# Attention over a 512-node binary tree, each node attending to its ancestors

A Trainium2 kernel in Tile, and a series of changes to it. Each change is traced through the code, then its result is given.

The 96 heads are taken in 12 groups of eight, and loop turn `i` computes the scores of pair `i`, one head on each partition half `a`, and the values of pair `i - 1`. GpSimd loads V of every group, and K and Q of later groups, as bf16 into three-slot `loads` tags, while group 0's K and Q come through fp32 staging tiles and `cast_first`. TensorE transposes keys and queries into PSUM, Vector evacuates them, and `scores1` and `scores2` add code products that push non-ancestors far below zero before ScalarE takes the exponential. `values` multiplies by V with a column of ones, and `norm` divides by the resulting sum before the stores. Tracked dependences and slot releases supply the waits between engines.

## The reference

~~~python
import numpy as np
def setup_inputs():
    batch, heads, seq, dim = 8, 12, 512, 64
    depth = int(np.log2(seq))
    return {
        "Q": np.random.randn(batch, heads, seq, dim).astype(np.float32),
        "K": np.random.randn(batch, heads, seq, dim).astype(np.float32),
        "V": np.random.randn(batch, heads, seq, dim).astype(np.float32),
    }
def reference(Q: np.ndarray, K: np.ndarray, V: np.ndarray) -> np.ndarray:
    batch, heads, seq, dim = Q.shape
    scale = 1.0 / np.sqrt(dim)
    mask = np.zeros((seq, seq))
    for i in range(seq):
        mask[i, i] = 1
        parent = i
        while parent > 0:
            parent = (parent - 1) // 2
            mask[i, parent] = 1
    scores = np.einsum('bhqd,bhkd->bhqk', Q, K) * scale
    scores = scores + (1 - mask) * (-1e9)
    weights = np.exp(scores - np.max(scores, axis=-1, keepdims=True))
    weights = weights / (np.sum(weights, axis=-1, keepdims=True) + 1e-10)
    return np.einsum('bhqk,bhkd->bhqd', weights, V).astype(np.float32)
import numpy as _np_drawn
_drawn = setup_inputs
def setup_inputs():
    _np_drawn.random.seed(105976188)
    return _drawn()
~~~

## The kernel

This version passes the check below.

~~~python
from contextlib import ExitStack
import numpy as np
import ml_dtypes
import concourse.bass as bass
import concourse.tile as tile
from concourse import bass_utils, mybir
from concourse._compat import with_exitstack
CODE = 2048.0
CODE_ROWS = 40
LOADED_ROWS = 48
NOUT = 10
BEHIND = 8
UNITS = (
    ("A", 3), ("B", 3), ("L", 3), ("L", 1), ("A", 0), ("B", 0),
    ("T", 3), ("T", 1), ("T", 0), ("T", 2),
    ("A", 1), ("B", 1), ("L", 0), ("L", 2), ("A", 2), ("B", 2),
)
ROWS = {"T": 0, "L": 32, "A": 64, "B": 96}
TOP = 6
TILE2 = (2, 10, 12, 0)
SELF = (2, 3, 2, 3)
ORDER = (2, 0, 3, 1)
PLACE = (1, 3, 0, 2)
KEY_SLOTS = ((3, 0), (1, 2))
def _nodes(u0):
    return np.concatenate(
        [4 * (ROWS[kind] + np.arange(32)) + t for kind, t in UNITS[u0:u0 + 4]]
    )
def _path(n):
    return [1.0 if c == "1" else -1.0 for c in bin(n + 1)[3:]]
def _mask_codes():
    k1 = np.zeros((64, 128), np.float32)
    q1 = np.zeros((64, 4, 4, 32), np.float32)
    k2 = np.zeros((64, 128), np.float32)
    q2 = np.zeros((64, 4, 4, 32), np.float32)
    def key(codes, row, bits, col, node):
        path = _path(node)
        assert len(path) <= bits
        codes[row:row + len(path), col] = np.array(path) * CODE
        codes[row + bits, col] = -len(path) * CODE
    def query(codes, row, bits, col, node):
        path = _path(node)[:bits]
        codes[(slice(row, row + len(path)),) + col] = path
        codes[(row + bits,) + col] = 1.0
    for c, node in enumerate(_nodes(TOP)):
        key(k1, 0, 7, c, node)
    for t in range(4):
        for c, node in enumerate(_nodes(TILE2[t])):
            key(k2, 10 * t, 9, c, node)
        for p in range(128):
            node = 4 * p + t
            col = (p % 4, PLACE[t], p // 4)
            query(q1, 0, 7, col, node)
            if p >= 32:
                query(q2, 10 * (SELF[t] if p < 64 else t), 9, col, node)
    return np.concatenate([k1, q1.reshape(64, -1), k2, q2.reshape(64, -1)], axis=1)
def _permutations():
    eye = np.eye(128, dtype=np.float32)
    blocks = []
    for block in (0, 1, 0, 2, 3):
        rows = [32 * h + 8 * block + c for c in range(8) for h in range(4)]
        blocks.append(eye[:, rows])
    return np.concatenate([eye] + blocks, axis=1)
@with_exitstack
def kernel_body(
    ctx: ExitStack,
    tc: tile.TileContext,
    Q: bass.AP,
    K: bass.AP,
    V: bass.AP,
    out: bass.AP,
):
    nc = tc.nc
    B, H, S, D = Q.shape
    P = nc.NUM_PARTITIONS
    assert S == 512 and D == 64 and P == 128 and (B * H) % 8 == 0
    scale = float(1.0 / np.sqrt(D))
    NH = B * H
    KB = 8
    GP = KB // 2
    NG = NH // KB
    NP = NG * GP
    fp32 = mybir.dt.float32
    bf16 = mybir.dt.bfloat16
    u32 = mybir.dt.uint32
    AF = mybir.ActivationFunctionType
    ALU = mybir.AluOpType
    Kc = K.rearrange("b h (p s) d -> (b h p) (s d)", s=16)
    Qc = Q.rearrange("b h (p s) d -> (b h p) (s d)", s=16)
    Vr = V.rearrange("b h (p t) d -> p (b h) (t d)", t=4)
    Or = out.rearrange("b h (p t) d -> p (b h) (t d)", t=4)
    perm_dram = nc.inline_tensor(_permutations().astype(ml_dtypes.bfloat16), name="tree_eye")
    code_dram = nc.inline_tensor(
        _mask_codes()[0:LOADED_ROWS].astype(ml_dtypes.bfloat16), name="tree_codes"
    )
    ctx.enter_context(tc.manual_schedule())
    consts = ctx.enter_context(tc.tile_pool(name="consts", bufs=1))
    loads = ctx.enter_context(tc.tile_pool(name="loads", bufs=3))
    work = ctx.enter_context(tc.tile_pool(name="work", bufs=2))
    etpool = ctx.enter_context(tc.tile_pool(name="etpool", bufs=3))
    small = ctx.enter_context(tc.tile_pool(name="small", bufs=4))
    opool = ctx.enter_context(tc.tile_pool(name="opool", bufs=NOUT))
    psS = ctx.enter_context(tc.tile_pool(name="psS", bufs=1, space=bass.MemoryType.PSUM))
    psT = ctx.enter_context(tc.tile_pool(name="psT", bufs=2, space=bass.MemoryType.PSUM))
    psO = ctx.enter_context(tc.tile_pool(name="psO", bufs=1, space=bass.MemoryType.PSUM))
    ptile = consts.tile([P, 288], bf16)
    codes = consts.tile([P, 1280], bf16)
    first = {name: opool.tile([P, 2, 16, D], fp32, name="of") for name in "KQ"}
    def first_load(eng, name, a):
        src = {"K": Kc, "Q": Qc}[name]
        return eng.dma_start(
            out=first[name][:, a, :, :].rearrange("p s d -> p (s d)"),
            in_=src[P * a:P * a + P, :],
        )
    first_load(nc.sync, "K", 0)
    first_load(nc.scalar, "K", 1)
    nc.sync.dma_start(out=ptile[:, :], in_=perm_dram.ap())
    first_load(nc.scalar, "Q", 1)
    first_load(nc.sync, "Q", 0)
    nc.sync.dma_start(out=codes[0:LOADED_ROWS, :], in_=code_dram.ap())
    eye = ptile[:, 0:128]
    def perm(start):
        return bass.AP(
            ptile.tensor, ptile[:, 128 + 32 * start:129 + 32 * start].offset,
            [list(ptile[:, :].ap[0]), [32 * (3 - start), 2], [1, 64]],
        )
    perms = (perm(1), perm(0))
    k1code = codes[:, 0:128]
    q1code = codes[:, 128:640]
    k2code = codes[:, 640:768]
    q2code = codes[:, 768:1280]
    idle = consts.tile([P, 512], bf16)
    nc.vector.memset(idle[:, :], 0.0)
    warm = small.tile([P, 1], fp32, name="warm")
    nc.vector.memset(warm[:, :], 0.0)
    nc.scalar.activation(out=warm[:, :], in_=warm[:, :], func=AF.Exp, scale=scale)
    NV = 3
    NE = 3
    vts, e2s = [], []
    for n in range(NE):
        e2_n = consts.tile([P, 2, 4, 128], bf16, name=f"e2_{n}")
        nc.vector.memset(e2_n[:, :, :, 0:32], 0.0)
        e2s.append(e2_n)
    for n in range(NV):
        vt_n = consts.tile([P, KB, 5, D + 2], bf16, name=f"vt{n}")
        nc.vector.memset(vt_n[:, :, :, D:D + 1], 1.0)
        vts.append(vt_n)
    ksts, qsts, vsts, kts, qts = {}, {}, {}, {}, {}
    pss, obs, ets, ofs = {}, {}, {}, {}
    def load_coarse(kept, name, src, g):
        kept[g] = loads.tile([P, 2, 16, D], bf16, name=name)
        rows = src[32 * KB * g:32 * KB * (g + 1), :]
        return nc.gpsimd.dma_start(
            out=kept[g][:, :, :, :].rearrange("p a s d -> p a (s d)"),
            in_=rows.rearrange("(a r) c -> r a c", a=2),
        )
    def load_k(g):
        return load_coarse(ksts, "kst", Kc, g)
    def load_q(g):
        return load_coarse(qsts, "qst", Qc, g)
    def load_v(g):
        vsts[g] = loads.tile([P, KB, 4, D], bf16, name="vst")
        return nc.gpsimd.dma_start(
            out=vsts[g][:, :, :, :].rearrange("p h t d -> p h (t d)"),
            in_=Vr[:, KB * g:KB * (g + 1), :],
        )
    def cast_first(copy, name, a):
        kept = {"K": ksts, "Q": qsts}[name]
        copy(out=kept[0][:, a, :, :], in_=first[name][:, a, :, :])
    def spread(copy, g, part):
        vt, vst = vts[g % NV][:, :, :, :].bitcast(u32), vsts[g][:, :, :, :].bitcast(u32)
        w = D // 2
        if part < 4:
            tile0, slot, step = ((1, 3, -3), (1, 1, 1), (2, 0, 3), (2, 2, -1))[part]
            src = vst[32:64, :, slot, :]
            src = bass.AP(
                src.tensor, src.offset, [list(src.ap[0]), list(src.ap[1]), [step * w, 2], [1, w]]
            )
            dst = vt[32 * part:32 * part + 32, :, tile0:tile0 + 3:2, 0:w]
        elif part < 6:
            r = part - 4
            src = vst[64:128, :, 1 - r:4 - r:2, :]
            dst = vt[64 * r:64 * r + 64, :, 2 - r:5 - r:2, 0:w]
        else:
            j = part - 6
            src = vst[0:32, :, UNITS[TOP + j][1], :]
            dst = vt[32 * j:32 * j + 32, :, 0, 0:w]
        return copy(out=dst, in_=src)
    def transpose(g, j):
        if j < 2:
            ps = psT.tile([P, 8, 8, 4, 4], bf16, name="pt")
            for b, t in enumerate(KEY_SLOTS[j]):
                for k in range(4):
                    for a in range(2):
                        half = slice(64 * a, 64 * a + 64)
                        nc.tensor.transpose(
                            out=ps[half, 4 * b:4 * b + 4, :, k, :].rearrange("p u c h -> p (u c) h"),
                            in_=ksts[g][:, a, 4 * k + t, :],
                            identity=perms[b],
                        )
        else:
            ps = psT.tile([P, 2, 4, 4, 32], bf16, name="pt")
            for kk in range(2):
                for t in range(4):
                    for a in range(2):
                        nc.tensor.transpose(
                            out=ps[64 * a:64 * a + 64, kk, :, PLACE[t], :],
                            in_=qsts[g][:, a, 4 * (2 * (j - 2) + kk) + t, :],
                            identity=eye,
                        )
        pss[g, j] = ps
    def evac(g, j):
        ps = pss.pop((g, j))
        if j < 2:
            if j == 0:
                kts[g] = work.tile([P, 16, 128], bf16, name="kt")
            src = ps[:, :, :, :, :].rearrange("p (x u) c k h -> p x u (c k h)", x=2)
            base = kts[g][:, :, :]
            def dst(first_unit, x, y):
                return bass.AP(
                    base.tensor, base[:, first_unit:first_unit + 1, :].offset,
                    [list(base.ap[0]), [128 * x, 2], [128 * y, 2], [1, 128]],
                )
            nc.vector.tensor_copy(out=dst((0, 10)[j], 4, 1), in_=src[:, :, 2:4, :])
            nc.vector.tensor_copy(out=dst((2, 3)[j], 6, 4), in_=src[:, :, 0:2, :])
        else:
            if j == 2:
                qts[g] = work.tile([P, 4, 4, 128], bf16, name="qt")
            nc.vector.tensor_copy(
                out=qts[g][:, 2 * (j - 2):2 * (j - 1), :, :].rearrange("p k h n -> p (k h n)"),
                in_=ps[:, :, :, :, :].rearrange("p k h t c -> p (k h t c)"),
            )
    def keys(i, a, u):
        g, x = divmod(i, GP)
        return kts[g][64 * a:64 * a + 64, :, :].rearrange("p u (j h) -> p (u j) h", h=4)[
            :, 32 * u:32 * u + 128, x
        ]
    def queries(i, a, lo, hi):
        g, x = divmod(i, GP)
        return qts[g][64 * a:64 * a + 64, :, x, lo // 4:hi // 4]
    def columns(whole, lo, hi):
        return whole.rearrange("p (k n) -> p k n", k=4)[:, :, lo // 4:hi // 4]
    def scores1(i):
        sp = psS.tile([P, 2, 512], fp32, name="s1")
        for a in range(2):
            rows = slice(64 * a, 64 * a + CODE_ROWS)
            nc.tensor.matmul(
                out=sp[:, a, :], lhsT=k1code[rows, :], rhs=q1code[rows, :], start=True, stop=False
            )
        for a in range(2):
            nc.tensor.matmul(
                out=columns(sp[:, a, :], 0, 512), lhsT=keys(i, a, TOP),
                rhs=queries(i, a, 0, 512), start=False, stop=True,
            )
        et = etpool.tile([P, 2, 4, 128], bf16, name="e1")
        nc.scalar.activation(
            out=et[:, :, :, :].rearrange("p a t (c k) -> p a (t c) k", k=4),
            in_=sp[:, :, :].rearrange("p a (k n) -> p a n k", k=4),
            func=AF.Exp, scale=scale,
        )
        ets[i] = et
    def scores2(i):
        sp = psS.tile([P, 2, 512], fp32, name="s2")
        for a in range(2):
            rows = slice(64 * a, 64 * a + CODE_ROWS)
            nc.tensor.matmul(
                out=columns(sp[:, a, :], 32, 512), lhsT=k2code[rows, :],
                rhs=columns(q2code[rows, :], 32, 512), start=True, stop=False,
            )
        for t, lo, hi in ((2, 32, 192), (0, 192, 256), (3, 288, 448), (1, 448, 512)):
            for a in range(2):
                nc.tensor.matmul(
                    out=columns(sp[:, a, :], lo, hi), lhsT=keys(i, a, TILE2[t]),
                    rhs=queries(i, a, lo, hi), start=False, stop=t == 1,
                )
        e2 = e2s[i % NE]
        src = sp[:, :, :].rearrange("p a (k t c) -> p a t c k", k=4, t=4)
        for a in range(2):
            nc.scalar.activation(
                out=e2[:, a, :, 32:128].rearrange("p t (c k) -> p t c k", k=4),
                in_=src[:, a, :, 8:32, :], func=AF.Exp, scale=scale,
            )
    def values(i):
        g, x = divmod(i, GP)
        if i < NP - 1:
            obs[i] = ob = psO.tile([P, 2, 512], fp32, name="ob")
        else:
            obs[i] = ob = psS.tile([P, 2, 512], fp32, name="s1")
        e1, e2, vt = ets.pop(i), e2s[i % NE], vts[g % NV]
        def product(e, a, t, tile_v, lo=0, hi=128, **flags):
            nc.tensor.matmul(
                out=ob[lo:hi, a, 65 * t:65 * t + 65],
                lhsT=e[:, a, PLACE[t], lo:hi],
                rhs=vt[:, GP * a + x, tile_v, 0:D + 1],
                **flags,
            )
        def halves(a):
            for t in (0, 1):
                product(e2, a, t, 1 + SELF[t], 0, 64, start=False, stop=t == 1)
                product(e2, a, t, 1 + t, 64, 128, start=False, stop=t == 1)
        for a in range(2):
            for t in range(4):
                product(e1, a, t, 0, start=t == 0, stop=False)
            for t in (2, 3):
                product(e2, a, t, 1 + t, start=False, stop=False)
            if i == NP - 1:
                halves(a)
        if i < NP - 1:
            for a in range(2):
                halves(a)
    def norm(i):
        g, x = divmod(i, GP)
        if x == 0:
            ofs[g] = opool.tile([P, 2, GP, 4, D], fp32, name="of")
        o4 = obs.pop(i)[:, :, 0:260].rearrange("p a (t c) -> p a t c", c=D + 1)
        rec = small.tile([P, 2, 4, 1], fp32, name="rec")
        for a, n in ((0, 2),) if i < NP - 1 else ((0, 1), (1, 1)):
            nc.vector.reciprocal(out=rec[:, a:a + n, :, :], in_=o4[:, a:a + n, :, D:D + 1])
            nc.vector.tensor_tensor(
                out=ofs[g][:, a:a + n, x, :, :],
                in0=o4[:, a:a + n, :, 0:D],
                in1=rec[:, a:a + n, :, :].to_broadcast([P, n, 4, D]),
                op=ALU.mult,
            )
    def store(eng, g, a):
        h = KB * g + GP * a
        return eng.dma_start(
            out=Or[:, h:h + GP, :],
            in_=ofs[g][:, a, :, :, :].rearrange("p h t d -> p h (t d)"),
        )
    def store_pair(eng, i, a=0, n=2):
        g, x = divmod(i, GP)
        h = KB * g + GP * a + x
        return eng.dma_start(
            out=Or[:, h:h + GP * (n - 1) + 1:GP, :],
            in_=ofs[g][:, a:a + n, x, :, :].rearrange("p h t d -> p h (t d)"),
        )
    def spread_all(copy, g, parts):
        for part in parts:
            spread(copy, g, part)
    def pool_program():
        yield -1, load_v, 0
        for g in (1, 2):
            yield -1, load_k, g
            yield -1, load_q, g
            yield -1, load_v, g
        yield 0, load_k, 3
        yield 0, load_q, 3
        yield -1, spread_pool, 0
        stored = 0
        for g in range(1, NG):
            yield 4 * g - 8, spread_pool, g
            if g + 2 < NG:
                yield 4 * g - 3, load_v, g + 2
            if g + 3 < NG:
                yield 4 * g - 3, load_k, g + 3
                yield 4 * g - 3, load_q, g + 3
            while stored < g + 3 - BEHIND:
                for a in range(2):
                    yield 4 * stored + 5, store, (stored, a)
                stored += 1
        for g in range(stored, NG - 1):
            for a in range(2):
                yield 4 * g + 5, store, (g, a)
        for x in range(3):
            yield NP - 3 + x, store_pair, NP - 4 + x
    POOL_PARTS = (6, 7, 8, 9, 4, 5, 3)
    VECTOR_PARTS = (0, 1, 2)
    def spread_pool(g):
        spread_all(nc.gpsimd.tensor_copy, g, POOL_PARTS if g else ())
    program = list(pool_program())
    def pool(i):
        while program and program[0][0] <= i:
            _, f, g = program.pop(0)
            if f is store:
                f(nc.gpsimd, *g)
            elif f is store_pair:
                f(nc.gpsimd, g)
            else:
                f(g)
    def spin(name, n):
        pool, tile_name = (psS, "s1") if name == "s1" else (psO, "ob")
        tile = pool.tile([P, 2, 512], fp32, name=tile_name)
        for _ in range(n):
            nc.tensor.matmul(
                out=tile[:, 0, :], lhsT=idle[:, 0:128], rhs=idle[:, :], start=True, stop=True
            )
    def turn_of(g, j):
        early = {1: (2, 2, 3, 3), 2: (5, 6, 6, 7), 3: (9, 10, 10, 11), 4: (12, 13, 13, 14)}
        return early[g][j] if g in early else 4 * (g - 1) + j - 1
    def spread_turns(g):
        return {0: (0, 0, 0), 1: (4, 4, 4)}.get(g, tuple(4 * g - 3 + n for n in range(3)))
    ksts[0] = loads.tile([P, 2, 16, D], bf16, name="kst")
    qsts[0] = loads.tile([P, 2, 16, D], bf16, name="qst")
    pool(-1)
    spin("s1", 12)
    cast_first(nc.vector.tensor_copy, "K", 0)
    cast_first(nc.scalar.copy, "K", 1)
    for j in range(2):
        transpose(0, j)
        evac(0, j)
    spin("s1", 7)
    nc.scalar.copy(out=codes[64:64 + CODE_ROWS, :], in_=codes[0:CODE_ROWS, :])
    cast_first(nc.scalar.copy, "Q", 1)
    cast_first(nc.vector.tensor_copy, "Q", 0)
    for j in range(2, 4):
        transpose(0, j)
        evac(0, j)
    spin("ob", 2)
    for i in range(NP + 1):
        if i < NP:
            scores1(i)
            scores2(i)
        steps = [(g, j) for g in range(1, NG) for j in range(4) if turn_of(g, j) == i]
        for n, (g, j) in enumerate(steps):
            transpose(g, j)
            evac(g, j)
            if n == 0 and i >= 1:
                values(i - 1)
                norm(i - 1)
        if not steps and i >= 1:
            values(i - 1)
            norm(i - 1)
        if i == 0:
            spread_all(nc.scalar.copy, 0, (4, 5))
            spread_all(nc.vector.tensor_copy, 0, (6, 7, 8, 9, 0, 1, 2, 3))
            spin("ob", 4)
        for g in range(1, NG):
            for part, turn in zip(VECTOR_PARTS, spread_turns(g)):
                if turn == i:
                    spread(nc.vector.tensor_copy, g, part)
        pool(i)
    assert not program
    store_pair(nc.sync, NP - 1, 0, 1)
    store_pair(nc.scalar, NP - 1, 1, 1)
_INS = ['Q', 'K', 'V']
_OUTS = [((8, 12, 512, 64), 'float32')]
def kernel(**inputs):
    import numpy as _np
    import concourse.bacc as _bacc
    import concourse.tile as _tile
    from concourse import mybir as _mybir
    from concourse.bass_utils import run_bass_kernel_spmd as _run
    nc = _bacc.Bacc("TRN2", target_bir_lowering=False, num_devices=1)
    arrays, args = {}, []
    for name in _INS:
        a = _np.ascontiguousarray(inputs[name])
        if a.dtype.kind in "iu":
            a = a.astype(_np.int64)
        arrays[f"in_{name}_dram"] = a
        args.append(nc.dram_tensor(f"in_{name}_dram", a.shape, _mybir.dt.from_np(a.dtype), kind="ExternalInput").ap())
    for i, (shape, dtype) in enumerate(_OUTS):
        dt = _mybir.dt.from_np(_np.dtype(dtype))
        args.append(nc.dram_tensor(f"out_{i}_dram", shape, dt, kind="ExternalOutput").ap())
    with _tile.TileContext(nc) as tc:
        kernel_body(tc, *args)
    r = _run(nc, [arrays], core_ids=[0])
    got = tuple(r.results[0][f"out_{i}_dram"] for i in range(len(_OUTS)))
    return got[0]
~~~

## The check

Each version is built for the chip and then run in the instruction-level simulator with its race detector on. The run must end, and the outputs must be finite and agree with the reference within bounds. A version can fail by a data race (a PSUM bank conflict among them), a semaphore race, a deadlock, NaN or inf, wrong values, a read of memory that it has not written, or a refusal by the build. The simulator fills memory that was never written with NaN and refuses most reads of bytes that still belong to an earlier tile. Tile gives a tile its slot at its first write; tiles of one tag take their slots in the order in which the code first writes them, while other ready work may be reordered; a deadlock over slots is found when the kernel is built.

## Change 1, to the kernel above

~~~diff
--- before.py
+++ after.py
@@ -166,6 +166,8 @@
         )
     def cast_first(copy, name, a):
         kept = {"K": ksts, "Q": qsts}[name]
+        if 0 not in kept:
+            kept[0] = loads.tile([P, 2, 16, D], bf16, name=name.lower() + "st")
         copy(out=kept[0][:, a, :, :], in_=first[name][:, a, :, :])
     def spread(copy, g, part):
         vt, vst = vts[g % NV][:, :, :, :].bitcast(u32), vsts[g][:, :, :, :].bitcast(u32)
@@ -390,8 +392,6 @@
         return early[g][j] if g in early else 4 * (g - 1) + j - 1
     def spread_turns(g):
         return {0: (0, 0, 0), 1: (4, 4, 4)}.get(g, tuple(4 * g - 3 + n for n in range(3)))
-    ksts[0] = loads.tile([P, 2, 16, D], bf16, name="kst")
-    qsts[0] = loads.tile([P, 2, 16, D], bf16, name="qst")
     pool(-1)
     spin("s1", 12)
     cast_first(nc.vector.tensor_copy, "K", 0)
~~~

The change drops the two up-front `loads.tile` calls for group 0 and lets `cast_first` create `ksts[0]` or `qsts[0]` when the entry is absent. Two things are to be checked: whether the tiles created in `cast_first` share the names `kst` and `qst` used by `load_coarse`, and whether group 0's tiles, first written after groups 1 and 2, still get a slot among `bufs=3` before group 3's loads.

`name.lower() + "st"` gives `kst` for "K" and `qst` for "Q", the strings that `load_k` and `load_q` hand to `load_coarse`. Pool `loads`, shape `[P, 2, 16, D]` and bf16 agree too. The first `cast_first` of each name creates the tile; the second finds key 0 in `kept` and writes the other index `a` of that same tile. Both halves thus lie in one tile of the shared tag when `transpose(0, j)` reads it.

`pool(-1)` stops at `yield 0, load_k, 3`, because 0 exceeds -1. By then groups 1 and 2 hold two of three `kst` slots and two of three `qst` slots. A slot is given at the first write, so the casts take the third of each, wherever the `loads.tile` call stands.

Group 3's loads are issued by `pool(0)`. They need group 0's slots back, whose readers are `transpose(0, 0)` to `transpose(0, 3)`, written before the loop. Those wait for sync and scalar DMAs, the casts and Vector's evacuations, none of which waits for group 3's loads, so they finish and the slots return.

Verdict: it passes the check.

Result: the version passed the check.

## Change 2, to the kernel above

~~~diff
--- before.py
+++ after.py
@@ -367,7 +367,7 @@
     POOL_PARTS = (6, 7, 8, 9, 4, 5, 3)
     VECTOR_PARTS = (0, 1, 2)
     def spread_pool(g):
-        spread_all(nc.gpsimd.tensor_copy, g, POOL_PARTS if g else ())
+        spread_all(nc.gpsimd.tensor_copy, g, POOL_PARTS if g else (6, 7, 8, 9))
     program = list(pool_program())
     def pool(i):
         while program and program[0][0] <= i:
~~~

The change makes `spread_pool` copy parts 6 to 9 of group 0 on GpSimd, while the Vector copies of those parts remain. Two things are to be checked: whether group 3's `load_k` and `load_q`, ahead of these copies in the Pool queue, get slots without needing PE work behind `values(0)`, and whether both writers put identical data in `vts[0]`, ordered before `values(0)` reads it.

In `pool(0)` the Pool queue carries `load_k` 3 and `load_q` 3, then the four new copies. Groups 1, 2 and 0 hold the three `kst` and three `qst` slots. Group 0's come free after `transpose(0, 0)` to `transpose(0, 3)`, which stand before the loop, while `values(0)` is written in turn 1. The loads therefore wait on no PE work from `values(0)` onward, and the copies behind them get their turn.

For parts 6 to 9, `spread` is called for both engines with the same `g` and `part`: source `vst[0:32, :, UNITS[TOP + j][1], :]`, with t of 3, 1, 0 and 2, and destination `vt[32 * j:32 * j + 32, :, 0, 0:w]`. Source and destination regions are equal, so the second write stores the words already there.

Vector's copies are traced first, Pool's after them in `pool(0)`, and the `product(e1, a, t, 0, ...)` matmuls of `values(0)` after both. The write-after-write and read-after-write dependences on `vts[0]` become semaphore waits in that order. `load_v` 3 at step 1 follows the Pool copies, and group 0's `vst` is held until they have read it.

Verdict: it passes the check.

Result: the version passed the check.

## Change 3, to the kernel above

~~~diff
--- before.py
+++ after.py
@@ -344,8 +344,8 @@
             yield -1, load_k, g
             yield -1, load_q, g
             yield -1, load_v, g
-        yield 0, load_k, 3
-        yield 0, load_q, 3
+        yield -1, load_k, 3
+        yield -1, load_q, 3
         yield -1, spread_pool, 0
         stored = 0
         for g in range(1, NG):
~~~

The change moves group 3's `load_k` and `load_q` from step 0 to step -1, so `pool(-1)` issues them, and `spread_pool` for group 0 follows at once. Two things are to be checked: whether the first writes of `ksts[0]` and `qsts[0]` in `cast_first` find a free slot among `bufs=3`, and whether whatever frees such a slot can run before group 0's transposes.

`loads` has `bufs=3`. At step -1 the list now yields `load_k` for groups 1, 2 and 3, all inside the `pool(-1)` call that stands above the casts. `ksts[0]` exists by then, but a tile takes its slot at its first write, and that is Vector's `cast_first` of "K", 0. Three tiles are written before it, so zero of three `kst` slots are free. The same holds for `qst`, whose casts are written after K's.

A slot returns when the transposes that read its tile are done. The earliest are group 1's, in turn 2. Each `transpose` first writes a tile of tag `pt`, and that tag keeps code order, so four group 0 tiles precede group 1's. The first of the four takes its data from `ksts[0]`.

The circle closes: cast, `kst` slot, group 1 transposes, group 0 transposes, cast. Pool stalls too. Its `load_v` 3 at step 1 finds groups 0, 1 and 2 in the three `vst` slots, and group 0's is read by the `spread` copies that Vector's queue holds behind the blocked cast. The build meets a deadlock.

Verdict: it deadlocks.

Result: the version deadlocked.

~~~text
DeadlockException: Deadlock detected!
Tile kst_111 (needed by I-152, InstTensorCopy from kernel.py::169) is waiting for a slot of tag 'kst' (without tag= or offset=, a tile's tag is its name) of pool 'loads' (bufs=3); all of that tag's slots are held by kst_115, kst_121, kst_127.
Tile vst_323 (needed by I-324, InstDMACopy from kernel.py::163) is waiting for a slot of tag 'vst' (without tag= or offset=, a tile's tag is its name) of pool 'loads' (bufs=3); all of that tag's slots are held by vst_113, vst_119, vst_125.
If the tiles on a line above must be live at the same time, raise bufs= for their tag or give some of them another tag.
  line 455, in kernel: with _tile.TileContext(nc) as tc:
~~~

## Change 4, to the kernel above

~~~diff
--- before.py
+++ after.py
@@ -106,18 +106,22 @@
     ptile = consts.tile([P, 288], bf16)
     codes = consts.tile([P, 1280], bf16)
     first = {name: opool.tile([P, 2, 16, D], fp32, name="of") for name in "KQ"}
-    def first_load(eng, name, a):
+    def first_load(eng, name, u, a):
         src = {"K": Kc, "Q": Qc}[name]
+        r = 128 * a + 64 * u
         return eng.dma_start(
-            out=first[name][:, a, :, :].rearrange("p s d -> p (s d)"),
-            in_=src[P * a:P * a + P, :],
-        )
-    first_load(nc.sync, "K", 0)
-    first_load(nc.scalar, "K", 1)
-    nc.sync.dma_start(out=ptile[:, :], in_=perm_dram.ap())
-    first_load(nc.scalar, "Q", 1)
-    first_load(nc.sync, "Q", 0)
+            out=first[name][64 * a:64 * a + 64, u, :, :].rearrange("p s d -> p (s d)"),
+            in_=src[r:r + 64, :],
+        )
+    first_load(nc.sync, "K", 0, 0)
+    first_load(nc.scalar, "K", 0, 1)
+    nc.scalar.dma_start(out=ptile[:, :], in_=perm_dram.ap())
+    first_load(nc.sync, "Q", 0, 0)
+    first_load(nc.scalar, "Q", 0, 1)
     nc.sync.dma_start(out=codes[0:LOADED_ROWS, :], in_=code_dram.ap())
+    for name in "KQ":
+        for a in range(2):
+            first_load(nc.sync, name, 1, a)
     eye = ptile[:, 0:128]
     def perm(start):
         return bass.AP(
~~~

The change splits each first K and Q load into 64-row pieces placed by partition half `a` and slot `u`, and reorders the queues, with `ptile` now loaded from `nc.scalar`. Two things are to be checked: whether the eight pieces write every element of `first` that `cast_first` reads, and whether the heads thereby placed in `ksts[0]` and `qsts[0]` match those that `values` and the stores index for group 0.

Each piece carries 64 rows of 1024 elements to partitions `64 * a:64 * a + 64` at slot `u`. Four pieces per name, two `u` by two `a`, fill all 128 partitions of both slots, so every element that `cast_first` copies has been written.

A head has 32 rows of `Kc` or `Qc`. Piece `(u, a)` starts at `r = 128 * a + 64 * u`, so it holds heads 4a + 2u and 4a + 2u + 1. Slot 0 now has heads 0, 1, 4, 5 down the partitions and slot 1 has heads 2, 3, 6, 7.

`transpose` sends slot `a` to partition half `a`, and `queries` and `keys` take block `x` of 32 partitions as one head. `values` pairs that with `vt[:, GP * a + x, ...]`, and `store` writes `ofs[g][:, a, ...]` from head `KB * g + GP * a`, so 4a + x is expected. With a = 0, x = 2 the scores are head 4's, but V and the output row are head 2's. Heads 2, 3, 4 and 5 of batch 0 get weights from heads 4, 5, 2 and 3, so those four outputs are wrong.

Verdict: it gives wrong values.

Result: the version gave wrong values.

~~~text
output 0 (8, 12, 512, 64): relative error 1.918e-01 (under 2e-2 is asked for); farthest at (0, 3, 346, 35): -0.6651647090911865 for 3.14083194732666
~~~
